# A change to a kernel

A Trainium2 kernel in Tile for eight cores. Each change is traced through the code before it is run; then its result is given, and at the end why.

## The inputs

From the reference program:

~~~python
D_MODEL = 1024
BATCH = 1
SEQ = 256
DEPTH = 1
CONV_WIDTH = 512
CONV_KERNEL = 3
N_HEADS = 8
HEAD_DIM = 64
ATTN_WIDTH = N_HEADS * HEAD_DIM
MOBA_BLOCK = 256
MOBA_TOPK = 3
QUERY_CHUNK = 32
N_GROUPS = 4
EXPERTS_PER_GROUP = 8
N_EXPERTS = N_GROUPS * EXPERTS_PER_GROUP
EXPERT_TOPK = 2
D_EXPERT = 256
LN_EPS = 1e-5
IN_COLS = 3 * CONV_WIDTH + 3 * ATTN_WIDTH + 2 * D_MODEL
SPLITS = [CONV_WIDTH, 2 * CONV_WIDTH, 3 * CONV_WIDTH,
          3 * CONV_WIDTH + ATTN_WIDTH, 3 * CONV_WIDTH + 2 * ATTN_WIDTH,
          3 * CONV_WIDTH + 3 * ATTN_WIDTH, 3 * CONV_WIDTH + 3 * ATTN_WIDTH + D_MODEL]
kernel_name = 'hybrid_conv_moba_hmoe'
_drawn_inputs = setup_float32
def setup_float32(seed: int = 0) -> dict:
    key = jax.random.key(0)
    ks = jax.random.split(key, 16)
    beta = (8.0 * DEPTH) ** -0.25
    nrm = lambda k, shape, sc: jax.random.normal(k, shape, jnp.float32) * sc
    ones = lambda n: jnp.ones((n,), jnp.float32)
    col_scale = jnp.concatenate([
        ones(CONV_WIDTH), ones(CONV_WIDTH), beta * ones(CONV_WIDTH),
        ones(ATTN_WIDTH), ones(ATTN_WIDTH), beta * ones(ATTN_WIDTH), ones(2 * D_MODEL)])
    return {
        'x': nrm(ks[0], (BATCH, SEQ, D_MODEL), 1.0),
        'w_in': nrm(ks[1], (DEPTH, D_MODEL, IN_COLS), D_MODEL ** -0.5) * col_scale,
        'conv_w': nrm(ks[2], (DEPTH, CONV_KERNEL, CONV_WIDTH), CONV_KERNEL ** -0.5),
        'w_out_conv': nrm(ks[3], (DEPTH, CONV_WIDTH, D_MODEL), beta * CONV_WIDTH ** -0.5),
        'w_out_attn': nrm(ks[4], (DEPTH, ATTN_WIDTH, D_MODEL), beta * ATTN_WIDTH ** -0.5),
        'w_o': nrm(ks[5], (DEPTH, D_MODEL, D_MODEL), beta * D_MODEL ** -0.5),
        'ln1_g': 1.0 + nrm(ks[6], (DEPTH, D_MODEL), 0.02),
        'ln1_b': nrm(ks[7], (DEPTH, D_MODEL), 0.02),
        'w_router_group': nrm(ks[8], (DEPTH, D_MODEL, N_GROUPS), D_MODEL ** -0.5),
        'w_router_expert': nrm(ks[9], (DEPTH, D_MODEL, N_EXPERTS), D_MODEL ** -0.5),
        'w_gate': nrm(ks[10], (DEPTH, N_EXPERTS, D_MODEL, D_EXPERT), beta * D_MODEL ** -0.5),
        'w_up': nrm(ks[11], (DEPTH, N_EXPERTS, D_MODEL, D_EXPERT), beta * D_MODEL ** -0.5),
        'w_down': nrm(ks[12], (DEPTH, N_EXPERTS, D_EXPERT, D_MODEL), beta * D_EXPERT ** -0.5),
        'ln2_g': 1.0 + nrm(ks[13], (DEPTH, D_MODEL), 0.02),
        'ln2_b': nrm(ks[14], (DEPTH, D_MODEL), 0.02),
    }
def setup_float32(seed=0):
    import zlib
    import numpy as np
    out = dict(_drawn_inputs(seed))
    spreads = {}
    factors = {'ln1_b': 2.755, 'ln2_g': 7.51, 'ln2_b': 7.873, 'ln1_g': 2.675}
    for name, (base, spread) in spreads.items():
        noise = np.random.default_rng([zlib.crc32(name.encode()), seed]).standard_normal(out[name].shape)
        drawn = base * np.exp(spread * noise) if base else spread * noise
        out[name] = __import__('jax').numpy.asarray(drawn.astype(out[name].dtype))
    for name, factor in factors.items():
        out[name] = (out[name] * factor).astype(out[name].dtype)
    return out
def setup_inputs():
    return {k: jnp.asarray(v).astype(jnp.bfloat16) for k, v in setup_float32(0).items()}
~~~

## The kernel

This version passes the check below.

~~~python
from concourse import mybir
import concourse.bass as bass
from concourse.libnrt import PhysicalAddress
from concourse.kernels.custom_comms.operand import get_peer_info
G8 = [list(range(8))]
BF = mybir.dt.bfloat16
F32 = mybir.dt.float32
I32 = mybir.dt.int32
OP = mybir.AluOpType
AF = mybir.ActivationFunctionType
AX = mybir.AxisListType
ET = mybir.EngineType
ALPHA = 2.0 ** 0.25
ALPHA_HI = 1.1875
BIG = 3.0e38
N0, N1, N2, N3, N4, N5, N6 = 1,6,.5,3,1.5,0,3
W1, W2, W3, W4, W5 = 0,0,8,1,2
MC, MS = ((0, 512), (512, 514)), (1, 12)
FC, FS = ((0, 512), (512, 256), (768, 260)), (5, 11, 13)
CAP = 32
SHARD = ("core_a", "core_b", "hbm")
QUARTER = ("core_b", "hbm")
def input_shard_spec():
    return {
        "w_out_conv": (None, None, QUARTER),
        "w_out_attn": (None, None, QUARTER),
        "w_o": (None, QUARTER, None),
        "w_gate": (None, SHARD, None, None),
        "w_up": (None, SHARD, None, None),
        "w_down": (None, SHARD, None, None),
    }
def kernel(tc, ins, outs):
    nc = tc.nc
    with tc.sbuf_pool(name="sb", bufs=1) as sb, tc.psum_pool(name="ps", bufs=5) as pp, tc.psum_pool(name="pw", bufs=1) as pw:
        def T(name, shape, dt=BF):
            return sb.tile(shape, dt, name=name)
        def PS(name, shape, dt=F32):
            return pp.tile(shape, dt, name=name, tag="ps")
        K = Kernel(tc, nc, ins, outs, T, PS)
        K.pwarm = pw.tile([128, 512], F32, name="pwarm")
        K.pz = pw.tile([128, 512], F32, name="pz")
        K.pst = pw.tile([128, 512], F32, name="pst")
        with tc.collective(
            replica_groups=G8,
            shared_outs=[t[:] for t in (K.chs, K.mrecv, K.lrecv, K.x1t, K.mown, K.cown, K.frecv, K.x2t)],
            sems=14,
        ) as cc:
            K.cc = cc
            with tc.manual_schedule(engines={ET.PE, ET.DVE, ET.Activation, ET.Pool, ET.SP}):
                K.run()
class Kernel:
    def __init__(self, tc, nc, ins, outs, T, PS):
        self.tc, self.nc, self.ins, self.outs, self.T, self.PS = tc, nc, ins, outs, T, PS
        self.chs = T("chs", [128, 4, 256])
        self.mrecv = T("mrecv", [128, 2, 1026])
        self.lrecv = T("lrecv", [128, 2, 36], F32)
        self.x1t = T("x1t", [128, 2, 1024])
        self.mown = T("mown", [128, 2, 4])
        self.cown = T("cown", [128, 2, 4], F32)
        self.frecv = T("frecv", [128, 2, 1028])
        self.x2t = T("x2t", [128, 2, 1024])
        self.wgu = T("wgu", [128, 4, 8, 512])
        self.wd = T("wd", [128, 4, 2, 1024])
        self.chunks = []
        for i, nm in enumerate(("w_gate", "w_up")):
            for kh in range(2):
                for e in range(4):
                    self.chunks.append((
                        self.wgu[:, e, kh * 4:kh * 4 + 4, i * 256:(i + 1) * 256],
                        ins[nm][0, e].rearrange("(k p) f -> p k f", p=128)[:, kh * 4:kh * 4 + 4, :],
                    ))
        for q in range(4):
            for e, n in ((0, 2), (2, 2)) if q < 3 else ((0, 2), (2, 1), (3, 1)):
                self.chunks.append((
                    self.wd[:, e:e + n, :, q * 256:(q + 1) * 256],
                    ins["w_down"][0, e:e + n].rearrange("e (k p) f -> p e k f", p=128)[:, :, :, q * 256:(q + 1) * 256],
                ))
    def weights(self, n, gate=None):
        while n > 0 and self.chunks:
            dst, src = self.chunks.pop(0)
            if n < 1:
                m = dst.shape[1] // 2
                self.chunks.insert(0, (dst[:, m:], src[:, m:]))
                dst, src = dst[:, :m], src[:, :m]
            self.after(self.nc.sync.dma_start(out=dst, in_=src), gate)
            n -= 1
    def after(self, ins, gate):
        if gate is not None:
            self.tc.add_manual_dep(ins.ins, gate.ins.name, mybir.DependencyInfo(mybir.DependencyClass.Sync, mybir.DependencyReason.DATA), reason="exchange first")
    def warm(self, n, cols=512):
        for _ in range(n):
            self.nc.tensor.matmul(self.pwarm[:, 0:cols], lhsT=self.zero[:, 0:128], rhs=self.zero[:, 0:cols], start=True, stop=True)
    def evac(self, i, out, in_):
        if i % 2:
            return self.nc.scalar.copy(out=out, in_=in_)
        return self.nc.vector.tensor_copy(out=out, in_=in_)
    def evac_sum(self, i, out, in_, acc):
        with self.nc.allow_low_precision(reason="summed in float32, rounded once"):
            if i % 2:
                return self.nc.scalar.activation(out=out, in_=in_, func=AF.Copy, accum_out=acc)
            return self.nc.vector.tensor_scalar(out=out, in0=in_, scalar1=1.0, scalar2=None, op0=OP.mult, op1=OP.add, accum_out=acc)
    def run(self):
        tc, nc, ins, outs, T, PS, cc = self.tc, self.nc, self.ins, self.outs, self.T, self.PS, self.cc
        V, S, P, PE, SP = nc.vector, nc.scalar, nc.gpsimd, nc.tensor, nc.sync
        mrecv, lrecv, x1t, mown, cown, frecv, x2t = self.mrecv, self.lrecv, self.x1t, self.mown, self.cown, self.frecv, self.x2t
        wgu, wd = self.wgu, self.wd
        x = ins["x"]
        xt = T("xt", [128, 2, 1024])
        for t in range(2):
            SP.dma_start(out=xt[:, t, :], in_=x[0, t * 128:(t + 1) * 128, :])
        pid_s = nc.scalar.partition_id()
        pid_sp = nc.sync.partition_id()
        pid_g = nc.gpsimd.partition_id()
        pid_v = nc.vector.partition_id()
        wqk = T("wqk", [128, 8, 128])
        wv = T("wv", [128, 8, 64])
        wcx = T("wcx", [128, 8, 128])
        wb = T("wb", [128, 8, 64])
        wg = T("wg", [128, 8, 256])
        win = ins["w_in"][0].rearrange("(k p) c -> p k c", p=128)
        def wslice(eng, pid, dst, sec):
            eng.dma_start(out=dst, in_=win[:, :, bass.ds(pid * 64 + 512 * sec, 64)])
        wslice(S, pid_s, wqk[:, :, 0:64], 3)
        wslice(S, pid_s, wqk[:, :, 64:128], 4)
        wslice(SP, pid_sp, wv[:], 5)
        wslice(SP, pid_sp, wcx[:, :, 0:64], 1)
        wslice(SP, pid_sp, wcx[:, :, 64:128], 2)
        wslice(SP, pid_sp, wb[:], 0)
        for i in range(2):
            SP.dma_start(out=wg[:, i * 4:i * 4 + 4, :], in_=win[:, i * 4:i * 4 + 4, bass.ds(pid_sp * 256 + 3072, 256)])
        wout = T("wout", [128, 4, 256])
        for arm in tc.SwitchCoreId([ET.SP], n=256):
            nm = ("w_out_conv", "w_out_attn")[arm.logical % 8 // 4]
            SP.dma_start(out=wout[:], in_=ins[nm][0].rearrange("(q s) c -> q s c", s=4))
        wo = T("wo", [128, 2, 1024])
        for i in range(2):
            SP.dma_start(out=wo[:, i, :], in_=ins["w_o"][0, i * 128:(i + 1) * 128, :])
        self.weights(N0)
        zero = self.zero = T("zero", [128, 512])
        V.memset(zero[:], 0.0)
        ident = T("ident", [128, 128])
        P.affine_select(out=ident[:], in_=zero[:, 0:128], pattern=[[-1, 128]], compare_op=OP.not_equal, fill=1.0, base=0, channel_multiplier=1)
        qa = T("qa", [65, 256])
        ka = T("ka", [65, 256])
        P.iota(ka[64:65, :], pattern=[[1, 256]], base=0, channel_multiplier=0, allow_small_or_imprecise_dtypes=True)
        cmask = T("cmask", [128, 256])
        V.memset(cmask[:, 0:128], 0.0)
        P.affine_select(out=cmask[:, 128:256], in_=zero[:, 0:128], pattern=[[-1, 128]], compare_op=OP.is_ge, fill=-1.0e30, base=0, channel_multiplier=1)
        ip = T("ip", [128, 1], I32)
        P.iota(ip[:], pattern=[[0, 1]], base=0, channel_multiplier=1)
        icol = T("icol", [128, 128], I32)
        P.iota(icol[:], pattern=[[1, 128]], base=0, channel_multiplier=0)
        cw = T("cw", [64, 3])
        P.dma_start(out=cw[:], in_=ins["conv_w"][0].rearrange("k c -> c k")[bass.ds(pid_g * 64, 64), :])
        xo = T("xo", [32, 1024])
        P.dma_start(out=xo[:], in_=x[0].rearrange("(t s a) c -> s t a c", t=2, s=8)[bass.ds(pid_g, 1)])
        wrg = T("wrg", [128, 8, 4])
        wre = T("wre", [128, 8, 32])
        P.dma_start(out=wre[:], in_=ins["w_router_expert"][0].rearrange("(p k) c -> p k c", k=8))
        P.dma_start(out=wrg[:], in_=ins["w_router_group"][0].rearrange("(p k) c -> p k c", k=8))
        gb8 = T("gb8", [128, 2, 8])
        for i, nm in enumerate(("ln1_g", "ln1_b")):
            P.dma_start(out=gb8[:, i, :], in_=ins[nm][0].rearrange("(p k) -> p k", k=8))
        incl = T("incl", [128, 128])
        P.affine_select(out=incl[:], in_=zero[:, 0:128], pattern=[[-1, 128]], compare_op=OP.is_gt, fill=1.0, base=0, channel_multiplier=1)
        iot = T("iot", [128, 32])
        P.iota(iot[:], pattern=[[1, 32]], base=1, channel_multiplier=0, allow_small_or_imprecise_dtypes=True)
        ones = T("ones", [128, 128])
        V.memset(ones[:], 1.0)
        bsel = T("bsel", [4, 128])
        bz = T("bz", [4, 128])
        P.affine_select(out=bz[:], in_=ones[0:4, :], pattern=[[1, 128]], compare_op=OP.is_ge, fill=0.0, base=0, channel_multiplier=-32)
        P.affine_select(out=bsel[:], in_=bz[:], pattern=[[-1, 128]], compare_op=OP.is_ge, fill=0.0, base=31, channel_multiplier=32)
        aI = T("aI", [128, 2, 128])
        for i, c in enumerate((ALPHA_HI, ALPHA - ALPHA_HI)):
            P.affine_select(out=aI[:, i, :], in_=zero[:, 0:128], pattern=[[-1, 128]], compare_op=OP.not_equal, fill=c, base=0, channel_multiplier=1)
        lnv = T("lnv", [4, 4, 256])
        for i, nm in enumerate(("ln1_g", "ln1_b", "ln2_g", "ln2_b")):
            P.dma_start(out=lnv[:, i, :], in_=ins[nm][0].rearrange("(j c) -> j c", j=4))
        slp = T("slp", [65, 8], F32)
        for h in range(8):
            V.memset(slp[64:65, h:h + 1], 2.0 ** -(h + 1))
        V.tensor_scalar(out=qa[64:65, :], in0=ones[64:65, 0:1].to_broadcast([1, 256]), scalar1=slp[64:65, bass.ds(pid_v, 1)], scalar2=None, op0=OP.mult)
        u = T("u", [64, 258])
        V.memset(u[:, 0:2], 0.0)
        self.eps = T("eps", [128, 1], F32)
        V.memset(self.eps[:], 1e-5)
        onem = T("onem", [128, 128], F32)
        V.memset(onem[:], 1.0 / 1024)
        lgt = T("lgt", [32, 44], F32)
        V.memset(lgt[:, 0:8], -BIG)
        self.warm(3)
        xT = T("xT", [128, 8, 256])
        for t in range(2):
            for q in range(2):
                pt = PS(f"pt{t}{q}", [128, 4, 128], BF)
                for k in range(4):
                    PE.transpose(pt[:, k, :], xt[:, t, (4 * q + k) * 128:(4 * q + k + 1) * 128], ident[:])
                self.evac(t == 0 and q == 1, xT[:, 4 * q:4 * q + 4, t * 128:(t + 1) * 128], pt[:])
        p32 = T("p32", [128, 1], I32)
        V.tensor_single_scalar(out=p32[:], in_=ip[:], scalar=31, op=OP.bitwise_and)
        p16 = T("p16", [128, 1], I32)
        V.tensor_single_scalar(out=p16[:], in_=ip[:], scalar=15, op=OP.bitwise_and)
        c32 = T("c32", [128, 128], I32)
        V.tensor_single_scalar(out=c32[:], in_=icol[:], scalar=31, op=OP.bitwise_and)
        p32f = T("p32f", [128, 1], F32)
        V.tensor_copy(out=p32f[:], in_=p32[:])
        gmat = T("gmat", [128, 128], F32)
        V.tensor_scalar(out=gmat[:], in0=c32[:], scalar1=p32f[:], scalar2=1.0 / 1024, op0=OP.is_equal, op1=OP.mult)
        gmatA = T("gmatA", [128, 128], F32)
        P.tensor_single_scalar(out=gmatA[:], in_=gmat[:], scalar=ALPHA, op=OP.mult)
        selp = T("selp", [128, 2], F32)
        sel = T("sel", [128, 2, 32])
        selF = T("selF", [128, 2, 32], F32)
        for t in range(2):
            V.tensor_scalar(out=selp[:, t:t + 1], in0=p16[:], scalar1=16.0 * t, scalar2=None, op0=OP.add)
            V.tensor_scalar(out=selF[:, t, :], in0=icol[:, 0:32], scalar1=selp[:, t:t + 1], scalar2=0.5 / ALPHA, op0=OP.is_equal, op1=OP.mult)
        V.tensor_single_scalar(out=sel[:], in_=selF[:], scalar=ALPHA, op=OP.mult)
        selM = T("selM", [128, 2, 128])
        P.tensor_single_scalar(out=selM[:].rearrange("p t (j r) -> p t j r", j=4), in_=sel[:].unsqueeze(2).to_broadcast([128, 2, 4, 32]), scalar=1.0 / 1024, op=OP.mult)
        pqk = PS("pqk", [128, 256])
        for k in range(8):
            PE.matmul(pqk[:], lhsT=wqk[:, k, :], rhs=xT[:, k, :], start=k == 0, stop=k == 7)
        S.mul(out=qa[0:64, :], in_=pqk[0:64, :], mul=0.125)
        V.tensor_copy(out=ka[0:64, :], in_=pqk[64:128, :])
        pv = PS("pv", [128, 2, 64])
        for t in range(2):
            for k in range(8):
                PE.matmul(pv[:, t, :], lhsT=xT[:, k, t * 128:(t + 1) * 128], rhs=wv[:, k, :], start=k == 0, stop=k == 7)
        dg = T("dg", [64, 3, 64])
        cwf = T("cwf", [64, 3], F32)
        ps0 = PS("ps0", [128, 128])
        PE.matmul(ps0[:], lhsT=qa[:, 0:128], rhs=ka[:, 0:128], start=True, stop=False)
        PE.matmul(ps0[:], lhsT=ident[:], rhs=cmask[:, 128:256], start=False, stop=True)
        ps1 = PS("ps1", [128, 256])
        PE.matmul(ps1[:], lhsT=qa[:, 128:256], rhs=ka[:], start=True, stop=False)
        PE.matmul(ps1[:], lhsT=ident[:], rhs=cmask[:], start=False, stop=True)
        nmx = T("nmx", [128, 2], F32)
        V.tensor_reduce(out=nmx[:, 0:1], in_=ps0[:], axis=AX.X, op=OP.max, negate=True)
        V.tensor_reduce(out=nmx[:, 1:2], in_=ps1[:], axis=AX.X, op=OP.max, negate=True)
        pr = T("pr", [128, 384])
        sm = T("sm", [128, 2], F32)
        vt = T("vt", [128, 2, 64])
        S.copy(out=vt[:], in_=pv[:])
        S.activation(out=pr[:, 0:128], in_=ps0[:], func=AF.Exp, bias=nmx[:, 0:1], scale=1.0, accum_out=sm[:, 0:1])
        S.activation(out=pr[:, 128:384], in_=ps1[:], func=AF.Exp, bias=nmx[:, 1:2], scale=1.0, accum_out=sm[:, 1:2])
        rs = T("rs", [128, 2], F32)
        pn = T("pn", [128, 384])
        V.reciprocal(out=rs[:, 0:1], in_=sm[:, 0:1])
        V.tensor_scalar(out=pn[:, 0:128], in0=pr[:, 0:128], scalar1=rs[:, 0:1], scalar2=None, op0=OP.mult)
        V.reciprocal(out=rs[:, 1:2], in_=sm[:, 1:2])
        V.tensor_scalar(out=pn[:, 128:384], in0=pr[:, 128:384], scalar1=rs[:, 1:2], scalar2=None, op0=OP.mult)
        V.tensor_copy(out=cwf[:], in_=cw[:])
        for k in range(3):
            V.tensor_scalar(out=dg[:, k, :], in0=ident[0:64, 0:64], scalar1=cwf[:, k:k + 1], scalar2=None, op0=OP.mult)
        pcx = PS("pcx", [128, 256])
        for k in range(8):
            PE.matmul(pcx[:], lhsT=wcx[:, k, :], rhs=xT[:, k, :], start=k == 0, stop=k == 7)
        cxs = T("cxs", [64, 256], F32)
        S.copy(out=cxs[:], in_=pcx[64:128, :])
        ppt = PS("ppt", [128, 3, 128], BF)
        pb = PS("pb", [64, 256])
        pT = T("pT", [128, 3, 128])
        ch = T("ch", [64, 8, 256])
        def proj_b(k0):
            for k in range(k0, k0 + 4):
                PE.matmul(pb[:], lhsT=wb[:, k, :], rhs=xT[:, k, :], start=k == 0, stop=k == 7)
        proj_b(0)
        for i in range(3):
            PE.transpose(ppt[:, i, :], pn[:, i * 128:(i + 1) * 128], ident[:])
        V.tensor_copy(out=pT[:], in_=ppt[:])
        V.tensor_tensor(out=u[:, 2:258], in0=pcx[0:64, :], in1=cxs[:], op=OP.mult)
        proj_b(4)
        bs = T("bs", [64, 256], F32)
        S.copy(out=bs[:], in_=pb[:])
        po = PS("po", [64, 256])
        PE.matmul(po[:, 0:128], lhsT=vt[:, 0, :], rhs=pT[:, 0, :], start=True, stop=True)
        PE.matmul(po[:, 128:256], lhsT=vt[:, 0, :], rhs=pT[:, 1, :], start=True, stop=False)
        PE.matmul(po[:, 128:256], lhsT=vt[:, 1, :], rhs=pT[:, 2, :], start=False, stop=True)
        pcv = PS("pcv", [64, 256])
        for k in range(3):
            PE.matmul(pcv[:], lhsT=dg[:, k, :], rhs=u[:, k:k + 256], start=k == 0, stop=k == 2)
        S.copy(out=ch[:, 4:8, :], in_=po[:].unsqueeze(1).to_broadcast([64, 4, 256]))
        V.tensor_tensor(out=ch[:, 0, :], in0=bs[:], in1=pcv[:], op=OP.mult)
        gate = V.tensor_copy(out=ch[:, 1:4, :], in_=ch[:, 0:1, :].to_broadcast([64, 3, 256]))
        n = cc.remote_dma_broadcast_einops(self.chs[:], ch[:], remote_sem=cc.sems[7], rearrange="R (p s) S f -> S (R p) s f", sizes={"S": 8, "p": 16, "s": 4})
        cc.wait_inc(cc.sems[7], n, acquire=[self.chs[:]])
        self.weights(N1, gate)
        th = T("th", [128, 2, 256], F32)
        for i in range(2):
            pg = PS(f"pg{i}", [128, 256])
            for k in range(8):
                PE.matmul(pg[:], lhsT=wg[:, k, i * 128:(i + 1) * 128], rhs=xT[:, k, :], start=k == 0, stop=k == 7)
            S.activation(out=th[:, i, :], in_=pg[:], func=AF.Tanh, scale=0.5)
        S.preload_act_table_set("natural_log_exp_and_others")
        wc = T("wc", [128, 8, 36], F32)
        for c0, c1, w in ((0, 4, wrg), (4, 36, wre)):
            V.scalar_tensor_tensor(out=wc[:, :, c0:c1], in0=w[:], scalar=ALPHA, in1=gb8[:, 0, :].unsqueeze(2).to_broadcast([128, 8, c1 - c0]), op0=OP.mult, op1=OP.mult)
        wcs = T("wcs", [128, 36], F32)
        V.tensor_reduce(out=wcs[:], in_=wc[:].rearrange("p k c -> p c k"), axis=AX.X, op=OP.add)
        wr = T("wr", [128, 8, 36])
        P.tensor_copy(out=wr[:, :, 0:4], in_=wrg[:])
        P.tensor_copy(out=wr[:, :, 4:36], in_=wre[:])
        bT = T("bT", [128, 8, 32])
        P.tensor_copy(out=bT[:], in_=gb8[:, 1, :].unsqueeze(2).to_broadcast([128, 8, 32]))
        pwt = [PS("pwt0", [128, 8, 128], BF)[:], self.pwarm[:].bitcast(BF).rearrange("p (k c) -> p k c", k=8)]
        woT = T("woT", [128, 2, 8, 128])
        for k in range(8):
            PE.transpose(pwt[0][:, k, :], wo[:, 0, k::8], ident[:])
        for i in range(2):
            V.tensor_copy(out=woT[:, 0, 4 * i:4 * i + 4], in_=pwt[0][:, 4 * i:4 * i + 4])
        pxt = self.pz[:, 0:128].bitcast(BF).rearrange("p (k c) -> p k c", k=8)
        for k in range(8):
            PE.transpose(pxt[:, k, :], xo[:, k::8], ident[0:32, 0:32])
        xoT = T("xoT", [128, 8, 32])
        pcm = PS("pcm", [128, 36])
        PE.matmul(pcm[:], lhsT=onem[:], rhs=wcs[:], start=True, stop=True)
        V.tensor_tensor(out=wc[:], in0=wc[:], in1=pcm[:].unsqueeze(1).to_broadcast([128, 8, 36]), op=OP.subtract)
        wc2 = T("wc2", [128, 2, 8, 36])
        yT = T("yT", [128, 2, 256])
        for i in range(2):
            py = PS(f"py{i}", [128, 256])
            for r in range(4):
                PE.matmul(py[:], lhsT=wout[:, r, i * 128:(i + 1) * 128], rhs=self.chs[:, r, :], start=r == 0, stop=r == 3)
            V.scalar_tensor_tensor(out=yT[:, i, :], in0=th[:, i, :], scalar=1.0, in1=py[:], op0=OP.add, op1=OP.mult)
        S.copy(out=wc2[:, 0], in_=wc[:])
        S.copy(out=xoT[:], in_=pxt)
        P.tensor_tensor(out=wc2[:, 1], in0=wc[:], in1=wc2[:, 0], op=OP.subtract)
        for k in range(8):
            PE.transpose(pwt[1][:, k, :], wo[:, 1, k::8], ident[:])
        S.copy(out=woT[:, 1], in_=pwt[1])
        mixs = T("mixs", [128, 2, 1026])
        lps = T("lps", [128, 2, 36], F32)
        nM = [0, 0]
        for h in range(2):
            for t in range(2):
                pm = PS(f"pm{t}{h}", [128, 512])
                for i in range(2):
                    PE.matmul(pm[:], lhsT=yT[:, i, t * 128:(t + 1) * 128], rhs=wo[:, i, h * 512:(h + 1) * 512], start=i == 0, stop=i == 1)
                done = self.evac_sum(t, mixs[:, t, h * 512:(h + 1) * 512], pm[:], mixs[:, t, 1024 + h:1025 + h])
                if t == 0:
                    self.weights((N2, N3)[h], done)
            nM[h] = self.scatter(cc.sems[MS[h]], mrecv, mixs, *MC[h])
        pww = PS("pww", [128, 2, 2, 36])
        for i in range(2):
            for k in range(8):
                PE.matmul(pww[:, i], lhsT=woT[:, i, k, :], rhs=wc2[:, :, k, :], start=k == 0, stop=k == 7)
        wow = T("wow", [128, 2, 2, 36])
        wof = T("wof", [128, 2, 36], F32)
        V.tensor_reduce(out=wof[:], in_=pww[:].rearrange("p i j c -> p i c j"), axis=AX.X, op=OP.add)
        S.copy(out=wow[:, 0], in_=wof[:])
        V.tensor_tensor(out=wow[:, 1], in0=wof[:], in1=wow[:, 0], op=OP.subtract)
        lnb = T("lnb", [128, 4, 256])
        pls = [PS(f"pl{i}", [128, 512]) for i in range(2)]
        PE.matmul(pls[0][:], lhsT=bsel[:], rhs=lnv[:, 0:2, :].rearrange("p a b -> p (a b)"), start=True, stop=True)
        z, pmn = self.pz[:, 0:256], self.pst[:, 8:10]
        for i in range(2):
            for j in range(4):
                PE.matmul(z[32 * j:32 * j + 32, :], lhsT=aI[0:32, i, 0:32], rhs=xo[:, j * 256:(j + 1) * 256], start=i == 0, stop=False, tile_position=(0, 32 * j))
        xs2 = T("xs", [32, 2], F32)
        P.memset(xs2[:], 0.0)
        pxs = self.pst[0:32, 24:25]
        for k in range(8):
            PE.matmul(pxs, lhsT=xoT[:, k, :], rhs=ones[:, 0:1], start=k == 0, stop=k == 7)
        S.copy(out=xs2[:, 0:1], in_=pxs)
        plp = PS("plp", [128, 2, 36])
        for t in range(2):
            for i in range(4):
                PE.matmul(plp[:, t, :], lhsT=yT[:, i % 2, t * 128:(t + 1) * 128], rhs=wow[:, i // 2, i % 2, :], start=i == 0, stop=i == 3)
        gate = S.copy(out=lps[:], in_=plp[:])
        nL = cc.remote_dma_broadcast_einops(lrecv[:], lps[:], remote_sem=cc.sems[8], rearrange="R (S a) t c -> S (R a) t c", sizes={"S": 8, "a": 16})
        self.weights(N4, gate)
        P.memset(x2t[:, :, 0:512], 0.0)
        V.tensor_copy(out=lnb[:, 0:2, :].rearrange("p a b -> p (a b)"), in_=pls[0][:])
        x1 = T("x1", [128, 256])
        PE.matmul(pmn, lhsT=gmatA[0:32, :], rhs=xs2[:], start=True, stop=False)
        self.warm(W2)
        for h in range(2):
            c0, w = MC[h]
            cc.wait_inc(cc.sems[MS[h]], nM[h], acquire=[mrecv[:, :, c0:c0 + w]])
            self.ln_add(z, mrecv, sel, (2 * h, 2 * h + 1))
        for t in range(2):
            PE.matmul(pmn, lhsT=selM[:, t, :], rhs=mrecv[:, t, 1024:1026], start=False, stop=t == 1)
        plg = PS("plg", [32, 36])
        for k in range(8):
            for i in range(2):
                PE.matmul(plg[:], lhsT=xoT[:, k, :], rhs=wc2[:, i, k, :], start=k + i == 0, stop=False)
        rstd, gate = self.ln("1", z, pmn, gmat, lnb[:, 0, :], lnb[:, 1, :], x1)
        PE.matmul(pls[1][:], lhsT=bsel[:], rhs=lnv[:, 2:4, :].rearrange("p a b -> p (a b)"), start=True, stop=True)
        pcb = PS("pcb", [32, 36])
        for k in range(8):
            PE.matmul(pcb[:], lhsT=bT[:, k, :], rhs=wr[:, k, :], start=k == 0, stop=k == 7)
        cst = T("cst", [32, 36], F32)
        S.copy(out=cst[:], in_=pcb[:])
        cc.wait_inc(cc.sems[8], nL, acquire=[lrecv[:]])
        for t in range(2):
            PE.matmul(plg[:], lhsT=selF[:, t, :], rhs=lrecv[:, t, :], start=False, stop=t == 1)
        self.weights(N5, gate)
        n1 = [0, 0]
        for j in range(4):
            n1[j // 2] += cc.remote_dma_broadcast_einops(
                x1t[:, :, j * 256:(j + 1) * 256], x1[32 * j:32 * j + 32, :], remote_sem=cc.sems[2 + 7 * (j // 2)],
                repeat="R (t a) c -> S (R a) t c", sizes={"R": 8, "a": 16})
        gtop = T("gtop", [32, 8], F32)
        etop = T("etop", [32, 8], F32)
        gpen = T("gpen", [32, 4], F32)
        el = T("el", [32, 32], F32)
        msk = T("msk", [32, 32])
        V.scalar_tensor_tensor(out=lgt[:, 8:44], in0=plg[:], scalar=rstd[0:32, :], in1=cst[:], op0=OP.mult, op1=OP.add)
        V.max(out=gtop[:], in_=lgt[:, 0:12])
        V.tensor_scalar(out=gpen[:], in0=lgt[:, 8:12], scalar1=gtop[:, 0:1], scalar2=-1.0e30, op0=OP.is_lt, op1=OP.mult)
        gate = V.tensor_tensor(
            out=el[:].rearrange("p (g e) -> p g e", g=4),
            in0=lgt[:, 12:44].rearrange("p (g e) -> p g e", g=4),
            in1=gpen[:].unsqueeze(2).to_broadcast([32, 4, 8]),
            op=OP.add,
        )
        V.max(out=etop[:], in_=el[:])
        V.tensor_scalar(out=msk[:], in0=el[:], scalar1=etop[:, 1:2], scalar2=None, op0=OP.is_ge)
        n = cc.remote_dma_broadcast_einops(mown[:], msk[:], remote_sem=cc.sems[3], rearrange="R (t a) (S e) -> S (R a) t e", sizes={"R": 8, "S": 8, "a": 16})
        cc.wait_inc(cc.sems[3], n, acquire=[mown[:]])
        self.weights(N6, gate)
        gsh = T("gsh", [32, 4], F32)
        gex = T("gex", [32, 4], F32)
        gsum = T("gsum", [32, 1], F32)
        esh = T("esh", [32, 32], F32)
        eex = T("eex", [32, 32], F32)
        eem = T("eem", [32, 32], F32)
        esum = T("esum", [32, 1], F32)
        comb = T("comb", [32, 32], F32)
        V.tensor_scalar(out=gsh[:], in0=lgt[:, 8:12], scalar1=gtop[:, 0:1], scalar2=None, op0=OP.subtract)
        S.activation(out=gex[:], in_=gsh[:], func=AF.Exp, accum_out=gsum[:])
        V.tensor_scalar(out=esh[:], in0=el[:], scalar1=etop[:, 0:1], scalar2=None, op0=OP.subtract)
        S.activation(out=eex[:], in_=esh[:], func=AF.Exp)
        S.preload_act_table(AF.Tanh)
        V.scalar_tensor_tensor(out=eem[:], in0=msk[:], scalar=1.0, in1=eex[:], op0=OP.mult, op1=OP.mult, accum_out=esum[:])
        V.tensor_tensor(out=esum[:], in0=esum[:], in1=gsum[:], op=OP.mult)
        V.reciprocal(out=esum[:], in_=esum[:])
        gate = V.tensor_scalar(out=comb[:], in0=eem[:], scalar1=esum[:], scalar2=None, op0=OP.mult)
        self.warm(W3)
        ppos = PS("ppos", [128, 2, 4])
        PE.matmul(ppos[:, 0, :], lhsT=incl[:], rhs=mown[:, 0, :], start=True, stop=True)
        PE.matmul(ppos[:, 1, :], lhsT=ones[:], rhs=mown[:, 0, :], start=True, stop=False)
        PE.matmul(ppos[:, 1, :], lhsT=incl[:], rhs=mown[:, 1, :], start=False, stop=True)
        for i in range(2):
            for j in range(4):
                PE.matmul(z[32 * j:32 * j + 32, :], lhsT=aI[:, i, 32 * j:32 * j + 32], rhs=x1[:], start=i == 0, stop=False, tile_position=(0, 32 * j))
        S.copy(out=lnb[:, 2:4, :].rearrange("p a b -> p (a b)"), in_=pls[1][:])
        pmk = T("pmk", [128, 2, 4])
        V.tensor_tensor(out=pmk[:], in0=ppos[:], in1=mown[:], op=OP.mult)
        n = cc.remote_dma_broadcast_einops(cown[:], comb[:], remote_sem=cc.sems[4], rearrange="R (t a) (S e) -> S (R a) t e", sizes={"R": 8, "S": 8, "a": 16})
        cc.wait_inc(cc.sems[4], n, acquire=[cown[:]])
        self.weights(99, gate)
        cnt = T("cnt", [128, 1], F32)
        V.tensor_reduce(out=cnt[:], in_=ppos[:].rearrange("p t e -> p (t e)"), axis=AX.X, op=OP.max)
        over = T("over", [128, 1], I32)
        V.tensor_single_scalar(out=over[:], in_=cnt[:], scalar=CAP + 0.5, op=OP.is_gt)
        s = T("s", [128, 8, 32])
        V.tensor_tensor(
            out=s[:],
            in0=iot[:].unsqueeze(1).to_broadcast([128, 8, 32]),
            in1=pmk[:].rearrange("p t e -> p (t e)").unsqueeze(2).to_broadcast([128, 8, 32]),
            op=OP.is_equal,
        )
        extra = T("extra", [128, 2, 1024])
        P.memset(extra[:], 0.0)
        self.overflow(over, extra, ident, pmk)
        sf = s[:].rearrange("p (t e) s -> p t (e s)", t=2)
        xg = T("xg", [128, 8, 128])
        for q in range(2):
            cc.wait_inc(cc.sems[2 + 7 * q], n1[q], acquire=[x1t[:, :, q * 512:(q + 1) * 512]])
            for i in range(2):
                pgx = PS(f"pgx{q}{i}", [128, 2, 128])
                for k in range(2):
                    kk = q * 4 + 2 * i + k
                    for t in range(2):
                        PE.matmul(pgx[:, k, :], lhsT=x1t[:, t, kk * 128:(kk + 1) * 128], rhs=sf[:, t, :], start=t == 0, stop=t == 1)
                self.evac(i, xg[:, kk - 1:kk + 1, :], pgx[:])
        sw = T("sw", [128, 8, 32])
        V.tensor_tensor(
            out=sw[:], in0=s[:],
            in1=cown[:].rearrange("p t e -> p (t e)").unsqueeze(2).to_broadcast([128, 8, 32]),
            op=OP.mult,
        )
        swf = sw[:].rearrange("p (t e) s -> p t (e s)", t=2)
        pga = PS("pga", [128, 256])
        pup = PS("pup", [128, 256])
        def gate_up(i, p_):
            for k in range(8):
                for e in range(4):
                    PE.matmul(p_[32 * e:32 * e + 32, :], lhsT=xg[:, k, 32 * e:32 * e + 32], rhs=wgu[:, e, k, i * 256:(i + 1) * 256], start=k == 0, stop=k == 7, tile_position=(0, 32 * e))
        gate_up(0, pga)
        self.warm(1)
        gate_up(1, pup)
        pmn = self.pst[:, 16:20]
        xs1 = T("xs1", [128, 4], F32)
        P.memset(xs1[:], 0.0)
        V.tensor_reduce(out=xs1[:, 0:1], in_=x1[:], axis=AX.X, op=OP.add)
        tg = T("tg", [128, 256], F32)
        S.activation(out=tg[:], in_=pga[:], func=AF.Tanh, scale=0.5)
        gg = T("gg", [128, 256], F32)
        V.scalar_tensor_tensor(out=gg[:], in0=tg[:], scalar=1.0, in1=pga[:], op0=OP.add, op1=OP.mult)
        psw = PS("psw", [128, 2, 128], BF)
        for t in range(2):
            PE.transpose(psw[:, t, :], swf[:, t, :], ident[:])
        swT = T("swT", [128, 2, 128])
        S.copy(out=swT[:], in_=psw[:])
        self.warm(1)
        PE.matmul(pmn, lhsT=gmatA[:], rhs=xs1[:], start=True, stop=False)
        hh = T("hh", [128, 256])
        hT = T("hT", [128, 2, 128])
        for f in range(2):
            V.tensor_tensor(out=hh[:, f * 128:(f + 1) * 128], in0=gg[:, f * 128:(f + 1) * 128], in1=pup[:, f * 128:(f + 1) * 128], op=OP.mult)
            ph = PS(f"ph{f}", [128, 128], BF)
            PE.transpose(ph[:], hh[:, f * 128:(f + 1) * 128], ident[:])
            self.evac(1 - f, hT[:, f, :], ph[:])
        yd = T("yd", [128, 1024])
        fsum = T("fsum", [128, 2, 1028])
        nF = []
        pyd = [None] * 4
        def down(q, experts, done=True):
            if pyd[q] is None:
                pyd[q] = PS(f"pyd{q}", [128, 256])
            for f in range(2):
                for e in experts:
                    PE.matmul(pyd[q][32 * e:32 * e + 32, :], lhsT=hT[:, f, 32 * e:32 * e + 32], rhs=wd[:, e, f, q * 256:(q + 1) * 256], start=f == 0, stop=f == 1, tile_position=(0, 32 * e))
            if done:
                r = slice(0, 32 * experts[-1] + 32)
                self.evac(q % 3 + 1, yd[r, q * 256:q * 256 + 256], pyd[q][r, :])
        hs = T("hs", [128, 2, 256])
        def spread():
            phs = PS("phs", [128, 2, 256])
            for f in range(2):
                PE.matmul(phs[:, f, :], lhsT=hh[96:128, f * 128:(f + 1) * 128], rhs=swT[96:128, :, :].rearrange("p t c -> p (t c)"), start=True, stop=True, tile_position=(96, 0))
            S.copy(out=hs[:], in_=phs[:])
        def last():
            for t in range(2):
                for f in range(2):
                    PE.matmul(pfs[3, t], lhsT=hs[:, f, t * 128:(t + 1) * 128], rhs=wd[:, 3, f, 768:1024], start=False, stop=False)
            for t in range(2):
                PE.matmul(pfs[3, t], lhsT=swT[0:96, t, :], rhs=yd[0:96, 768:1024], start=False, stop=True)
                self.evac_sum(t, fsum[:, t, 768:1024], pfs[3, t], fsum[:, t, 1027:1028])
        pfs = {}
        def begin(q, tiles):
            for t in range(2):
                pfs[q, t] = tiles[t]
                PE.matmul(tiles[t], lhsT=ident[:], rhs=extra[:, t, q * 256:(q + 1) * 256], start=True, stop=False)
        def scat(q):
            c = slice(q * 256, (q + 1) * 256)
            for t in range(2):
                PE.matmul(pfs[q, t], lhsT=swT[:, t, :], rhs=yd[:, c], start=False, stop=True)
                self.evac_sum(t, fsum[:, t, c], pfs[q, t], fsum[:, t, 1024 + q:1025 + q])
        spread()
        down(0, range(4))
        down(1, range(4))
        for q in range(2):
            begin(q, [PS(f"pf{q}{t}", [128, 256])[:] for t in range(2)])
            scat(q)
        nF.append(self.scatter(cc.sems[FS[0]], frecv, fsum, *FC[0]))
        down(2, range(4))
        begin(2, [PS(f"pf2{t}", [128, 256])[:] for t in range(2)])
        begin(3, [PS("pf30", [128, 256])[:], self.pwarm[:, 0:256]])
        down(3, (0, 1), done=False)
        down(3, (2,))
        scat(2)
        nF.append(self.scatter(cc.sems[FS[1]], frecv, fsum, *FC[1]))
        last()
        nF.append(self.scatter(cc.sems[FS[2]], frecv, fsum, *FC[2]))
        S.preload_act_table_set("natural_log_exp_and_others")
        self.warm(W5)
        x2 = T("x2", [128, 256])
        for q, js in enumerate(((0, 1), (2,), (3,))):
            c0, w = FC[q]
            cc.wait_inc(cc.sems[FS[q]], nF[q], acquire=[frecv[:, :, c0:c0 + w]])
            self.ln_add(z, frecv, sel, js)
        for t in range(2):
            PE.matmul(pmn, lhsT=selM[:, t, :], rhs=frecv[:, t, 1024:1028], start=False, stop=t == 1)
        self.ln("2", z, pmn, gmat, lnb[:, 2, :], lnb[:, 3, :], x2)
        for arm in tc.SwitchCoreId([ET.Pool], n=256):
            r = arm.logical % 8
            chip = [PhysicalAddress(arm.pa.node_id, arm.pa.rid, i) for i in range(8)]
            to = get_peer_info(arm.pa, next(p for p in chip if p.to_logical() % 8 == 0))
            pieces = [
                ([bass.Src(x2[32 * j + 16 * t:32 * j + 16 * t + 16, :])],
                 [bass.Dst(x2t[16 * r:16 * r + 16, t, j * 256:(j + 1) * 256], rid=to.peer_routing_id, pnc=to.peer_pid, write_sem=cc.sems[6].sem)])
                for t in range(2) for j in range(2)
            ]
            cc.remote_dma_fused([bass.RemoteDMATransfer(dma_engine_mask=to.peer_dma_mask, pieces=pieces)])
            n = 0
            for j in (2, 3):
                n += cc.remote_dma_broadcast_einops(
                    x2t[:, :, j * 256:(j + 1) * 256], x2[32 * j:32 * j + 32, :], remote_sem=cc.sems[10],
                    repeat="R (t a) c -> S (R a) t c", sizes={"R": 8, "a": 16})
            if r == 0:
                cc.wait_inc(cc.sems[6], sum(bin(get_peer_info(p, arm.pa).peer_dma_mask).count("1") for p in chip), acquire=[x2t[:, :, 0:512]])
        cc.wait_inc(cc.sems[10], n, acquire=[x2t[:, :, 512:1024]])
        out = outs[0][0].rearrange("(t p) c -> p t c", t=2)
        for h in range(2):
            c = slice(h * 512, (h + 1) * 512)
            (SP, S)[h].dma_start(out=out[:, :, c], in_=x2t[:, :, c])
    def overflow(self, over, extra, ident, pmk):
        nc, tc, T, bank = self.nc, self.tc, self.T, self.pwarm
        V, S, PE = nc.vector, nc.scalar, nc.tensor
        rv = nc.values_load(over[127:128, 0:1], engines=[ET.PE, ET.DVE, ET.Activation], min_val=0, max_val=1, skip_runtime_bounds_check_because="the result of a comparison is 0 or 1")
        x1T = T("x1T", [128, 8, 256])
        co = T("co", [128, 8], F32)
        ot = T("ot", [128, 256], F32)
        og = T("og", [128, 256], F32)
        oh = T("oh", [128, 256])
        ohT = T("ohT", [128, 4, 2, 256])
        with tc.If(rv > 0):
            V.scalar_tensor_tensor(out=co[:], in0=pmk[:].rearrange("p t e -> p (t e)"), scalar=CAP + 0.5, in1=self.cown[:].rearrange("p t e -> p (t e)"), op0=OP.is_gt, op1=OP.mult)
            for t in range(2):
                for q in range(2):
                    pt = bank[:].bitcast(BF)[:, 0:512].rearrange("p (k c) -> p k c", k=4)
                    for k in range(4):
                        PE.transpose(pt[:, k, :], self.x1t[:, t, (4 * q + k) * 128:(4 * q + k + 1) * 128], ident[:])
                    self.evac(q, x1T[:, 4 * q:4 * q + 4, t * 128:(t + 1) * 128], pt)
            for e in range(4):
                for t in range(2):
                    for k in range(8):
                        PE.matmul(bank[:], lhsT=x1T[:, k, t * 128:(t + 1) * 128], rhs=self.wgu[:, e, k, :], start=k == 0, stop=k == 7)
                    S.activation(out=ot[:], in_=bank[:, 0:256], func=AF.Tanh, scale=0.5)
                    V.scalar_tensor_tensor(out=og[:], in0=ot[:], scalar=1.0, in1=bank[:, 0:256], op0=OP.add, op1=OP.mult)
                    V.scalar_tensor_tensor(out=oh[:], in0=og[:], scalar=co[:, 4 * t + e:4 * t + e + 1], in1=bank[:, 256:512], op0=OP.mult, op1=OP.mult)
                    poh = bank[:].bitcast(BF)[:, 0:256].rearrange("p (f c) -> p f c", f=2)
                    for f in range(2):
                        PE.transpose(poh[:, f, :], oh[:, f * 128:(f + 1) * 128], ident[:])
                    S.copy(out=ohT[:, e, :, t * 128:(t + 1) * 128], in_=poh)
            for t in range(2):
                for h in range(2):
                    for e in range(4):
                        for f in range(2):
                            PE.matmul(bank[:], lhsT=ohT[:, e, f, t * 128:(t + 1) * 128], rhs=self.wd[:, e, f, h * 512:(h + 1) * 512], start=e + f == 0, stop=e + f == 4)
                    self.evac(h, extra[:, t, h * 512:(h + 1) * 512], bank[:])
    def scatter(self, sem, dst, src, c0, w):
        c = slice(c0, c0 + w)
        return self.cc.remote_dma_broadcast_einops(dst[:, :, c], src[:, :, c], remote_sem=sem, rearrange="R (S a) t c -> S (R a) t c", sizes={"S": 8, "a": 16})
    def ln_add(self, z, recv, sel, js):
        for t in range(2):
            for j in js:
                self.nc.tensor.matmul(z[32 * j:32 * j + 32, :], lhsT=sel[:, t, :], rhs=recv[:, t, j * 256:(j + 1) * 256], start=False, stop=t == 1, tile_position=(0, 32 * j))
    def ln(self, tag, z, pmn, gmat, g, b, out):
        nc, T = self.nc, self.T
        V, S, P, PE = nc.vector, nc.scalar, nc.gpsimd, nc.tensor
        nmean = T("nmean" + tag, [128, 1], F32)
        V.tensor_reduce(out=nmean[:], in_=pmn, axis=AX.X, op=OP.add, negate=True)
        m2 = T("m2" + tag, [128, 1], F32)
        V.scalar_tensor_tensor(out=m2[:], in0=nmean[:], scalar=nmean[:], in1=self.eps[:], op0=OP.mult, op1=OP.subtract, reverse1=True)
        sq = T("sq" + tag, [128, 256])
        sqs = T("sqs" + tag, [128, 1], F32)
        S.activation(out=sq[:], in_=z, func=AF.Square, accum_out=sqs[:])
        zc = T("zc" + tag, [128, 256], F32)
        V.scalar_tensor_tensor(out=zc[:], in0=z, scalar=nmean[:], in1=g, op0=OP.add, op1=OP.mult)
        PE.matmul(self.pst[:, 0:1], lhsT=gmat[:], rhs=sqs[:], start=True, stop=True)
        lnv = T("logv" + tag, [128, 1], F32)
        S.activation(out=lnv[:], in_=self.pst[:, 0:1], func=AF.Ln, bias=m2[:], scale=1.0)
        rstd = T("rstd" + tag, [128, 1], F32)
        S.activation(out=rstd[:], in_=lnv[:], func=AF.Exp, scale=-0.5)
        return rstd, V.scalar_tensor_tensor(out=out[:], in0=zc[:], scalar=rstd[:], in1=b, op0=OP.mult, op1=OP.add)
~~~

## The check

Each version is built for the chip and then run in the instruction-level simulator with its race detector on. The run must end, and the outputs must be finite and agree with the reference within bounds. A version can fail by a data race, a semaphore race, a deadlock, NaN or inf, wrong values, a read of memory that it has not written, or a refusal by the build. The simulator fills memory that was never written with NaN and refuses most reads of bytes that still belong to an earlier tile. Tile gives a tile its slot at its first write; tiles of one tag take their slots in the order in which the code first writes them, while other ready work may be reordered; a deadlock over slots is found when the kernel is built.

## Change 1, to the kernel above

~~~diff
--- before.py
+++ after.py
@@ -17,7 +17,7 @@
 W1, W2, W3, W4, W5 = 0,0,8,1,2
 MC, MS = ((0, 512), (512, 514)), (1, 12)
 FC, FS = ((0, 512), (512, 256), (768, 260)), (5, 11, 13)
-CAP = 32
+CAP = 8
 SHARD = ("core_a", "core_b", "hbm")
 QUARTER = ("core_b", "hbm")
 def input_shard_spec():
@@ -165,6 +165,7 @@
         P.affine_select(out=incl[:], in_=zero[:, 0:128], pattern=[[-1, 128]], compare_op=OP.is_gt, fill=1.0, base=0, channel_multiplier=1)
         iot = T("iot", [128, 32])
         P.iota(iot[:], pattern=[[1, 32]], base=1, channel_multiplier=0, allow_small_or_imprecise_dtypes=True)
+        V.memset(iot[:, 8:32], -5.0)
         ones = T("ones", [128, 128])
         V.memset(ones[:], 1.0)
         bsel = T("bsel", [4, 128])
~~~

### Trace

1. Hunk 1: `CAP = 32` becomes 8. CAP feeds `scalar=CAP + 0.5` in `over` and in `co`, so both thresholds go from 32.5 to 8.5. Hunk 2: `V.memset(iot[:, 8:32], -5.0)` is added, a DVE write over columns 8..31 of SBUF tile `iot` [128, 32] bf16. No tag, shape, bank or semaphore is altered.

2. The memset. `P.iota(iot[:], pattern=[[1, 32]], base=1...)` writes 1..32 on Pool, then DVE overwrites columns 8..31. Could the iota land last? Both touch one tile, so the tracked write-after-write gives DVE a wait on Pool. The only reader, the `V.tensor_tensor` that makes `s`, follows on the tile dependency. Columns 0..7 hold 1..8; the rest hold -5, exact in bf16. The write is SBUF on DVE and legal.

3. Selection. `incl` keeps 0 where p-f > 0 and fills 1 elsewhere, so `ppos` is an inclusive count; for t=1, `ones` adds the total of the first half. `pmk = ppos*mown` is 0 or a position from 1 up. Position 1 matches column 0, position 8 matches column 7, position 9 matches nothing, and -5 never matches. Columns 8..31 of `s` are therefore zero, giving finite zero columns in `xg` and `sw`. Assignments at positions 9 and above leave the main path and must come through `overflow`.

4. Is the branch taken? 256 tokens times `EXPERT_TOPK = 2` give at least 512 mask entries over 32 experts, an average of 16. Some expert thus has at least 16, above 8.5. On its owner, `ppos[127, 1, e]` is at least 16, `cnt` at partition 127 exceeds 8.5, `over[127]` is 1, and `tc.If(rv > 0)` runs. With 32.5 the branch needed an expert with 33 tokens, twice the average; the printed lines do not give the actual counts.

5. The body's arithmetic. `co` takes `cown` where `pmk` > 8.5, the complement of step 3. Column `4 * t + e` matches "p t e". In `wgu`, 0:256 is gate and 256:512 is up; `(tanh+1)*gate*up` agrees with `gg*pup`. In the down loop `e + f == 0` is only the first matmul and `e + f == 4` only e=3, f=1. `extra` enters each `pfs` through `ident` in `begin`. The values close if the inputs are there.

6. The body's bank. `bank` is `pwarm`: transposes fill 512 bf16, evacuations read them, then 512 fp32 columns are used. `poh` overlays columns 0:128 after `oh` has read gate and up. All are accesses of one tile, ordered by dependencies. The last of the `wgu` and `wd` loads were issued by `self.weights(99, gate)` before the call, and all are local, tracked writes.

7. Who writes `x1t`, and what orders the read in the branch? The body begins with `PE.transpose(pt[:, k, :], self.x1t[:, t, ...], ident[:])`; t=0, q=0, k=0 reads columns 0:128, and t=1, q=1, k=3 reads 896:1024. The writers are eight cores' `remote_dma_broadcast_einops` calls with `cc.sems[2 + 7 * (j // 2)]`, semaphores 2 and 9. The matching `cc.wait_inc(cc.sems[2 + 7 * q], n1[q], acquire=[x1t...])` stands in the `for q` loop, after `self.overflow(over, extra, ident, pmk)`. At the transposes no printed wait on 2 or 9 has been passed.

8. Does another wait cover it? `over` depends on `mown`, after semaphore 3; `co` depends on `cown`, after semaphore 4. Both broadcasts are issued after x1 on each sender, and the expert softmax gives x1 time to land. The Trainium skill's DMA page says a later transfer's completion does not show that an earlier one has landed on its other engines, and that a transfer's own full semaphore count is the proof. Nothing printed makes the sender await x1's completion before sending `mown` or `cown`. Semaphores 3 and 4 therefore do not order these bytes.

9. Other places: the later wait on x1t still serves the gather, and `extra` is written by Pool's memset before the branch's evacuations in tracked order. Neither adds a fault.

10. Weighing: the new slot contents are sound and the branch's algebra is consistent. The certain new event is that the branch runs and reads `x1t` with remote writes unordered against it. Stale or NaN bytes are possible by timing, but the missing order exists on every schedule. The forecast is a data race on `x1t` between the remote broadcasts and the overflow transposes.

Verdict before the run: it fails with a data race (chance of passing: 21 in 100).

### Result

The version failed with a data race.

~~~text
concourse.bass_interp.WorkerRaceCondition: Worker process crashed during simulation: 2 (exit code 1), 3 (exit code 1), 6 (exit code 1), 7 (exit code 1)
Worker 2 raised bass_rust.RaceCondition: Multi-core race on x1t_106: prior op issued by core 1, current op issued by core 1 (detected on core 1)
READ(x1t_106) without proper synchronization with prior op WRITE(x1t_106) that updates collective_2_88 to 2, but this READ only waited on collective_2_88 >= 0.
Prior Instruction I-860 :  PL RemoteDMABroadcastHostgenTriggerAnt wait:S[DVE_88]>=62 out=[dt.bfloat16@x1t_106_set:[[2048, 128], [1024, 2], [1, 256]]] in=[dt.bfloat16@x1_799_set:[[256, 32], [1, 256]]] contiguous_bytes=512 remote_sem=103 remote_sem_name=collective_2_88 local_sem_update=SyncUpdate(sync_type='semaphore', id=136, ant_name='DMAHOSTGEN1_88', update_mode='sem-add-imm', update_value=16, update_reg=None) src_stride_d=0 src_stride_i=4194304 src_stride_j=262144 dst_stride_s=4194304 dst_stride_i=2048 dst_stride_j=262144 dim_i=2 dim_j=16 dst_shared=False cce=0 cce_dtype=0 replica_group_size [cut]
Current Instruction I-2724 :  PE Ldweights in=[dt.bfloat16@x1t_106_set:[[2048, 128], [1, 128]]] is_transpose=True tile_size=(128, 128) tile_position=(0, 0)  layer=timed_kernel
Prior Instruction Traceback:
File "kernel.py", line 50, in kernel
K.run()
File "kernel.py", line 402, in run
n1[j // 2] += cc.remote_dma_broadcast_einops(
Current Instruction Traceback:
File "kernel.py"
~~~

## Trying a fix

Step 7 found this fault. The message's WRITE(x1t_106) is core 1's broadcast, raising collective_2_88 to 2; its READ, Ldweights I-2724, waited for >= 0. Both x1t acquisitions must precede `self.overflow`, with counts `n1[0]` and `n1[1]`, because the transposes read both halves. Its second traceback is cut.

~~~diff
--- before.py
+++ after.py
@@ -466,9 +466,10 @@
         extra = T("extra", [128, 2, 1024])
         P.memset(extra[:], 0.0)
+        for q in range(2):
+            cc.wait_inc(cc.sems[2 + 7 * q], n1[q], acquire=[x1t[:, :, q * 512:(q + 1) * 512]])
         self.overflow(over, extra, ident, pmk)
         sf = s[:].rearrange("p (t e) s -> p t (e s)", t=2)
         xg = T("xg", [128, 8, 128])
         for q in range(2):
-            cc.wait_inc(cc.sems[2 + 7 * q], n1[q], acquire=[x1t[:, :, q * 512:(q + 1) * 512]])
             for i in range(2):
                 pgx = PS(f"pgx{q}{i}", [128, 2, 128])
~~~

Declaring each count before the call makes the branch's transposes and the later gather wait for semaphores 2 and 9. Each count is still announced once, the sends already precede it, and a declaration holds no engine, so no new cycle or space appears. The remaining risk is the branch itself, now taken: its values, its register-guarded waits at the join, or its use of `pwarm` could hide a fault. Its algebra and tile order appear sound. Chance of passing: 84 in 100.

The patched version passed the check.

The run confirms that both halves of `x1t` are ordered and that the taken branch agrees with the reference; the patched version was not run on a chip. The patch cures the fault and keeps the whole change. The gather waits as before, and the branch's reads of `x1t` give up their freedom to start before `x1` lands. "must precede `self.overflow`" is too strict: the declarations need only precede its `tc.If(rv > 0)`. No other place needs mending.

## Why change 1 failed

`cc.wait_inc` by default executes nothing: of this core's reads and writes of the acquired buffer, only those that come later in the code wait for the count. That rule is settled from the tools' source. Before the change the branch was likely never taken, because `over` needed more than 32 tokens on one expert, so its reads, already written ahead of the declarations, likely never executed.

The Trainium skill's DMA page leaves the order unguaranteed, but no printed run shows stale data. On a chip the copies are triggered before the mask exchange that the branch awaits, and as far as is printed only the checker objects.

The trace in hindsight. The forecast was right. Steps 4, 7 and 8 decided it, and their deciding points hold: the branch runs, its reads of `x1t` come before the declarations for semaphores 2 and 9, and semaphores 3 and 4 give no cover. Of the two exchanges, the first four transposes hang only on that of `mown`, through `over`; the later ones reuse the bank after an evacuation on DVE that stands behind `co`, hence behind `cown` too. Step 7 has one false detail, which does not touch the forecast: the branch body begins with the `V.scalar_tensor_tensor` that writes `co`, and the transpose is only its first read of `x1t`. The patched version, with the same memset and CAP, bears out steps 2, 3 and 5 for this input. The token counts stay unprinted, so the untaken branch of the kernel before the change is likely, not shown. No second fault appeared.

To carry over. When a changed threshold makes a rarely taken branch run, check that each remotely written buffer read in it has its `cc.wait_inc` with `acquire=` earlier in the code than the read.
